# Multi-layer attention and feed-forward network with split float32r matmuls

A Trainium2 kernel in Tile, and a series of changes to it. Each change is traced through the code, then its result is given.

The kernel runs a 512-token network with feature-major tiles of [128, 512]: a first mixer, a convolutional FFN, then layers of SwiGLU, mixer and per-layer embedding blocks. Each projection operand is split into float32r `hi` and `lo` parts, and `acc` adds three products in PSUM. Projections are Python generators in a work queue; `later` and `result` defer row statistics and hold PSUM evacuations until the normalising tile `x.R` exists. Gate projections in the SwiGLU blocks may use `seven`, a seven-product block multiplication over sums made by `half_sums`. Tile derives semaphores from tile accesses, and tagged pools with a fixed number of slots bound which tiles live at once.

## The inputs

The reference program's inputs, by name, type and shape:

~~~text
x: float32 [1, 512, 1024]
norm_mix_g: float32 [1, 1024]
norm_ffn_g: float32 [1, 1024]
norm_final_g: float32 [1024]
w_in: float32 [1, 1024, 2988]
fox_b_f: float32 [1, 4]
t5_bias: float32 [32, 8]
w_gate: float32 [1, 4, 1024, 1024]
w_branch: float32 [1, 4, 256, 1024]
w_out: float32 [1, 1024, 1024]
w_up: float32 [1, 1024, 5632]
conv_w: float32 [1, 3, 5632]
conv_b: float32 [1, 5632]
w_down: float32 [1, 2816, 1024]
p_2: float32 [2, 1, 512, 256]
positions_2: int32 [1, 512]
ffn1_norm_2: float32 [2, 1024]
ffn1_w_gate_2: float32 [2, 1024, 2816]
ffn1_w_up_2: float32 [2, 1024, 2816]
ffn1_w_down_2: float32 [2, 2816, 1024]
mix_norm_2: float32 [2, 1024]
w_in_2: float32 [2, 1024, 3488]
mla_q_norm_2: float32 [2, 256]
mla_w_uq_2: float32 [2, 256, 384]
mla_kv_norm_2: float32 [2, 128]
mla_w_ukv_2: float32 [2, 128, 512]
sg_ln_2: float32 [2, 256]
sg_w_s_2: float32 [2, 4, 128, 128]
sg_b_s_2: float32 [2, 4, 128]
hg_lb_logits_2: float32 [2, 512]
hg_norm_2: float32 [2, 256]
ret_norm_2: float32 [2, 256]
w_out_2: float32 [2, 1024, 1024]
ffn2_norm_2: float32 [2, 1024]
ffn2_w_gate_2: float32 [2, 1024, 2816]
ffn2_w_up_2: float32 [2, 1024, 2816]
ffn2_w_down_2: float32 [2, 2816, 1024]
ple_norm_2: float32 [2, 1024]
ple_w_proj_2: float32 [2, 256, 1024]
ple_w_gate_2: float32 [2, 1024, 1024]
final_norm_2: float32 [1024]
~~~

## The kernel

This version passes the check below. Parts that the changes do not touch are left out, as marked.

~~~python
import math
from contextlib import ExitStack, contextmanager
import numpy as np
import concourse.bass as bass
import concourse.tile as tile
from concourse import mybir
from concourse.bass import AP
F32 = mybir.dt.float32
F32R = mybir.dt.float32r
BF16 = mybir.dt.bfloat16
I32 = mybir.dt.int32
U32 = mybir.dt.uint32
AF = mybir.ActivationFunctionType
OP = mybir.AluOpType
AX = mybir.AxisListType
P = 128
T = 512
NT = 4
D = 1024
KD = 8
FF = 2816
KF = 22
NEG = -1e30
TAKEN = -3e38
# ... lines 25 to 67 left out
PASS = 0.2134 / 512
CS, CE, AS, AE, WT = 0.0, 0.85, 0.0, 0.8, 180
FB, SK = {"W": 5, "P": 3}, 1
FS = dict(W=18, G=8, Y=4, A=16)
AO = 8
BO = {"W": 6, "P": 2}
DRAM, DRAM1 = True, True
MBK = {"W": 2, "P1": 3, "P2": 3}
MW, MQ, MV = 10, 8, "hq"
BR = True
BP, LP = {"W": 6, "P": 2}, True
POW, MP = 2, 0
LOW = 200
KEEP = 2
EARLY = 3
LATE = 5.0, 8.0
FF_SLOTS = dict(U=16, S=16, B=16, V4=4)
THIRDS = (0, 1, 2, 3), (4, 5, 6, 7), (8, 9, 10)
BESIDE = 0, 0, 1, 0, 1, 0, 0
MA, MB, YN = 13, 13, 8
RAW, SPL = 3, 3
AHEAD, EVAC, BEHIND = 1000, -1000, 1000
class Work:
    def __init__(self, gen):
        self.gen, self.done = gen, False
class Stream:
    def __init__(self, gen, n, start, end, lane=""):
        self.gen, self.n, self.start, self.end, self.lane = gen, n, start, end, lane
        self.blocked = None
        self.at = 0.0
    def time(self):
        return self.start + (self.end - self.start) * self.at / self.n
class Scale:
    def __init__(self, R=None, r=None):
        self.R, self.r = R, r
class Net:
    def __init__(self, ctx, tc, a):
        self.tc, self.nc, self.a = tc, tc.nc, a
        nc = tc.nc
        pool = lambda **k: ctx.enter_context(tc.tile_pool(**k))
# ... lines 108 to 128 left out
        self.ident = cp.tile([P, P], F32, name="ident")
        nc.sync.dma_start(self.ident, a["ident"])
        self.ones = cp.tile([P, 1], F32, name="ones")
        nc.vector.memset(self.ones, 1.0)
        self.mhalf = cp.tile([P, POW], F32, name="mhalf")
        nc.vector.memset(self.mhalf, -0.5)
        self.halfpi = cp.tile([P, 1], F32, name="halfpi")
        nc.vector.memset(self.halfpi, math.pi / 2)
        self.identb = cp.tile([P, P], BF16, name="identb")
        nc.vector.tensor_copy(self.identb, self.ident)
        self.identr = cp.tile([P, P], F32R, name="identr")
        nc.vector.tensor_copy(self.identr, self.ident)
    def push(self, gen, soon=False):
        w = Work(gen)
        self.queue.insert(1 if soon else len(self.queue), w)
        return w
# ... lines 145 to 161 left out
    def later(self, *items):
        self.late += [(self.clock + t, f) for t, f in items]
    def run_late(self, all=False):
        while self.late and (all or self.clock >= self.late[0][0]):
            self.late[0][1]()
            self.late.pop(0)
        if not self.late:
            for evac, j, p in self.held:
                evac(j, p)
            self.held = []
    def result(self, evac, j, p):
        if self.late:
            self.held.append((evac, j, p))
        else:
            evac(j, p)
    def need(self, *works):
        while not all(w.done for w in works):
            self.step()
        if self.held:
            self.run_late(True)
    def drain(self):
        while self.queue:
            self.step()
    def merge(self, streams, total, end):
        self.spent = 0.0
        live = list(streams)
        tc = self.tc
        for s in live:
            s.rank = tc.cur_priority
        self.rank = tc.cur_priority + EVAC
        while live:
            ready = [s for s in live if s.blocked is None or s.blocked()]
            if not ready:
                self.step()
                continue
            s = min(ready, key=Stream.time)
            if self.queue and self.spent / total * end < s.time():
                self.step()
                continue
            self.lane, tc.cur_priority = s.lane, s.rank
            try:
                s.blocked = next(s.gen)
                s.at += s.blocked is None
            except StopIteration:
                live.remove(s)
            self.lane, s.rank = "", tc.cur_priority
        self.drain()
        tc.cur_priority = max([self.rank] + [s.rank for s in streams])
        self.rank = None
    def nm(self, s):
        self.n += 1
        return f"{s}{self.n}"
    PLACE = {"h": "H", "mix": "H", "xh": "X", "xl": "X", "mh": "X", "ml": "X", "uh": "U", "ul": "U",
             "sxh": "S", "sxl": "S", "wb": "B", "wt4": "V4",
             "qk": "W", "V": "W", "rc": "W", "hq": "Q", "yh": "Y", "yl": "Y", "oh": "Y", "ol": "Y", "gate": "G"}
    SHORT = ("sv", "R", "sq", "g", "u", "hd", "cv", "rows", "out", "lv", "rst", "rt")
    def S(self, name="s", dt=F32):
        tag = self.PLACE.get(name, "T" if name in self.SHORT else "A" + self.lane)
        if tag not in self.slots:
            tag = "T"
        return self.pools[tag].tile([P, T], dt, name=self.nm(name), tag=tag, bufs=self.slots[tag])
    @contextmanager
    def phase(self, banks, **slots):
        pool = lambda **k: self.tc.tile_pool(name=self.nm("ph"), bufs=1, reuse_waits="tile", **k)
        with pool() as p, pool(space=bass.MemoryType.PSUM) as q:
            self.slots.update(slots)
            self.pools.update(dict.fromkeys(slots, p))
            self.banks, self.bank_pool = banks, q
            yield
        for t in slots:
            del self.slots[t], self.pools[t]
    def bank(self, tag, name):
        if tag not in self.banks:
            tag = next(t for t in ("P", "P2", "W") if t in self.banks)
        return self.bank_pool.tile([P, T], F32, name=self.nm(name), tag="b" + tag, bufs=self.banks[tag])
    def ps(self):
        return self.bank("P" + self.lane, "p")
    def wps(self):
        return self.bank(self.spare.pop(0) if self.spare else "W", "w")
    class Pair(list):
# ... lines 242 to 244 left out
    def pair(self, name):
        return self.Pair([self.S(name) for _ in range(2)])
    def act(self, group, *args, **kw):
        if group != self.group:
            self.group, self.before, self.members = group, self.members, []
            if group == "log":
                with self.after(self.before):
                    self.nc.scalar.preload_act_table_set("natural_log_exp_and_others")
        with self.after(self.before):
            self.members.append(self.nc.scalar.activation(*args, **kw).ins)
    @contextmanager
    def after(self, instructions):
        with ExitStack() as stack:
            for i in instructions[-40:]:
                stack.enter_context(self.tc.issue_after(i))
            yield
    def small(self, n, name="m"):
        return self.tp.tile([P, n], F32, name=self.nm(name), tag=f"t{n}")
    def copy(self, out, in_):
# ... lines 264 to 266 left out
        else:
            self.nc.vector.tensor_copy(out, in_)
    def split(self, src, hi, lo, scale=None):
        nc = self.nc
        if scale is None:
            nc.scalar.activation(hi, src, AF.Copy)
            nc.vector.tensor_tensor(lo, src, hi.bitcast(F32), op=OP.subtract)
        else:
            nc.scalar.activation(hi, src, AF.Copy, scale=scale)
            nc.vector.scalar_tensor_tensor(lo, src, scale, hi.bitcast(F32), op0=OP.mult, op1=OP.subtract)
    def wunit(self, W, k0, nk, segs, rep=1):
# ... lines 278 to 282 left out
        raw = self.rp.tile([P, 1024], F32, name=self.nm("raw"), tag="raw")
# ... lines 284 to 296 left out
        wh = self.wp.tile([P, 1024], F32R, name=self.nm("wh"), tag="wh")
        wl = self.wp.tile([P, 1024], F32R, name=self.nm("wl"), tag="wl")
# ... lines 299 to 310 left out
    def units(self, W, K, segs, rep=1):
        ncol = sum(n for _, n in segs) * rep
        step = max(1, min(K, 1024 // ncol))
        for k0 in range(0, K, step):
            nk = min(step, K - k0)
            yield k0, nk, self.wunit(W, k0, nk, segs, rep)
    def acc(self, out, wh, wl, xh, xl, first, last, swap=False, shared=False):
        mm, tc = self.nc.tensor.matmul, self.tc
        own = tc.cur_priority
        if self.filling:
            tc.cur_priority += BEHIND
        prod = ((wh, xl), (wl, xh), (wh, xh))
        for i, (w, x) in enumerate(prod):
            l, r = (x, w) if swap else (w, x)
            mm(out, l, r, start=first and i == 0, stop=last and i == 2, skip_group_check=shared)
        tc.cur_priority = own + 3
    def proj_a(self, W, K, segs, xh, xl, evac, rep=1, m=P, n=T):
        ncol = sum(n for _, n in segs) * rep
        nm = ncol // m
        ps = [self.wps() for _ in range(nm)]
        for k0, nk, (h, l) in self.units(W, K, segs, rep):
            for j in range(nm):
                for k in range(nk):
                    self.acc(ps[j][:m, :n], h[:, k, j * m:(j + 1) * m], l[:, k, j * m:(j + 1) * m],
                             xh[k0 + k], xl[k0 + k], k0 + k == 0, k0 + k == K - 1)
                if k0 + nk == K:
                    self.result(evac, j, ps[j])
                yield nk * 3 * n * PASS
    def proj_b(self, W, K, segs, xh, xl, evac):
        ncol = sum(n for _, n in segs)
        shared = ncol <= 256
        if shared:
            ps = [self.wps() for _ in range(2)]
            ps = [ps[t // 2][:, (t % 2) * 256:(t % 2) * 256 + ncol] for t in range(NT)]
        else:
            ps = [self.wps()[:, :ncol] for _ in range(NT)]
        for k0, nk, (h, l) in self.units(W, K, segs):
            for t in range(NT):
                for k in range(nk):
                    s = slice(t * P, (t + 1) * P)
                    self.acc(ps[t], h[:, k], l[:, k], xh[k0 + k][:, s], xl[k0 + k][:, s],
                             k0 + k == 0 and (not shared or t % 2 == 0), k0 + k == K - 1, swap=True, shared=shared)
                if k0 + nk == K:
                    self.result(evac, t, ps[t])
                yield nk * 3 * ncol * PASS
    def half_sums(self, x):
        nc, tt = self.nc, self.nc.vector.tensor_tensor
        out = [([], []) for _ in range(4)]
        for g in range(2):
            f = {}
            for k in (2 * g, 2 * g + 1, 2 * g + 4, 2 * g + 5):
                f[k] = self.S("uh")
                tt(f[k], x.hi[k].bitcast(F32), x.lo[k].bitcast(F32), op=OP.add)
            s = [self.S("uh") for _ in range(4)]
            for i in range(2):
                a, b = f[2 * g + i], f[2 * g + i + 4]
                one, two, c = slice(0, 256), slice(256, 512), slice(256 * i, 256 * i + 256)
                tt(s[0][:, c], a[:, two], b[:, two], op=OP.add)
                tt(s[1][:, c], s[0][:, c], a[:, one], op=OP.subtract)
                tt(s[2][:, c], a[:, one], a[:, two], op=OP.subtract)
                tt(s[3][:, c], b[:, one], s[1][:, c], op=OP.subtract)
            for t, (hi, lo) in zip(s, out):
                h, l = self.S("sxh", F32R), self.S("sxl", F32R)
                self.split(t, h, l)
                for y, z in ((hi, h), (lo, l)):
                    y += [z[:, :256], z[:, 256:]]
        return out
    def seven(self, W, c0, x, sums, evac):
        nc, tt = self.nc, self.nc.vector.tensor_tensor
        raw = []
        for k0 in (0, 4):
            t = self.rp.tile([P, 1024], F32, name=self.nm("raw"), tag="raw").rearrange("p (k c) -> p k c", k=4)
            nc.sync.dma_start(t, W[k0 * P:(k0 + 4) * P, c0:c0 + 256].rearrange("(k p) c -> p k c", p=P))
            raw += [t[:, :, :P], t[:, :, P:]]
        b11, b12, b21, b22 = raw
        both = [self.wp.tile([P, 1024], F32R, name=self.nm(n), tag=n) for n in ("wh", "wl")]
        four = lambda t: t.rearrange("p (k c) -> p k c", k=4)
        def minus(a, b):
            t = four(self.S("wt4"))
            tt(t, a, b, op=OP.subtract)
            return t
        def parts(src, at=None):
            if at is None:
                hi, lo = (four(self.S("wb", F32R)) for _ in range(2))
            else:
                hi, lo = (four(t[:, at * T:(at + 1) * T]) for t in both)
            self.split(src, hi, lo)
            return hi, lo
        one, two = slice(0, 256), slice(256, 512)
        cut = lambda k0, c: tuple([t[:, c] for t in y[k0:k0 + 4]] for y in (x.hi, x.lo))
        bank, other = self.wps(), self.wps()
        X, y, z, v = bank[:, one], bank[:, two], other[:, one], other[:, two]
        def product(out, b, a, first=False):
            for k in range(4):
                self.acc(out, b[0][:, k], b[1][:, k], a[0][k], a[1][k], first and k == 0, k == 3, shared=True)
            return 4 * 3 * 256 * PASS
        def keep(p):
            t = self.S("sv")
            nc.scalar.activation(t[:, one], p, AF.Copy)
            return t[:, one]
        time = product(X, parts(b11, 0), cut(0, one), True)
        p1 = keep(X)
        t1 = minus(b12, b11)
        yield time
        time = product(z, parts(t1), sums[0], True)
        p5 = keep(z)
        t2 = minus(b22, t1)
        yield time
        time = product(y, parts(t2), sums[1])
        tt(y, y, p1, op=OP.add)
        tt(z, y, p5, op=OP.add)
        yield time
        t3, t4 = minus(b22, b12), minus(b21, t2)
        yield product(X, parts(b21, 1), cut(4, one))
        time = product(y, parts(t3), sums[2])
        tt(v, y, p5, op=OP.add)
        yield time
        time = product(z, parts(b22), sums[3])
        evac(1, other)
        yield time
        time = product(y, parts(t4), cut(4, two))
        evac(0, bank)
        yield time
    def beside(self, long, short, at):
        for i, t in enumerate(long):
            yield t
            for _ in range(at[i]):
                yield next(short)
        yield from short
    def columns(self, parts, dma):
        nc = self.nc
        total = sum(ap.shape[0] for _, ap in parts)
        colt = self.cp.tile([P, total], F32, name=self.nm("colt"))
        at = 0
        groups = []
        for key, ap in parts:
            self.cols[key] = colt[:, at:at + ap.shape[0]]
            r = 0
            while r < ap.shape[0]:
                g, o = divmod(at + r, P)
                n = min(P - o, ap.shape[0] - r)
                if g == len(groups):
                    groups.append([])
                groups[g].append((o, ap[r:r + n]))
                r += n
            at += ap.shape[0]
        for g, items in enumerate(groups):
            t = self.S("rows")
            rows = min(P, total - g * P)
            for o, ap in items:
                dma(t[o:o + ap.shape[0], :P], ap)
            p = self.ps()
            nc.tensor.transpose(p[:, :rows], t[:rows, :P], self.ident[:rows, :rows])
            nc.vector.tensor_copy(colt[:, g * P:g * P + rows], p[:, :rows])
    def col(self, key, i=0):
        return self.cols[key][:, i:i + 1]
    class Next:
        def __init__(self, net, gain, scales=(None,)):
            self.net, self.gain, self.scales = net, gain, scales
            self.hi, self.lo = [None] * KD, [None] * KD
            self.acc = [None] * len(scales)
        def add(self, k, t):
            net, nc = self.net, self.net.nc
            if self.gain is not None:
                self.hi[k], self.lo[k] = net.S("xh", F32R), net.S("xl", F32R)
                net.split(t, self.hi[k], self.lo[k], self.gain(k))
            for i, scale in enumerate(self.scales):
                sq = net.S("sq")
                if scale is None:
                    nc.scalar.activation(sq, t, AF.Square)
                else:
                    nc.scalar.activation(sq, t, AF.Square, scale=scale(k))
                if self.acc[i] is None:
                    self.acc[i] = sq
                else:
                    nc.vector.tensor_tensor(self.acc[i], self.acc[i], sq, op=OP.add)
        def start(self, long=True):
            net = self.net
            def rows():
                self.r = net.rstd(net.token_sums(self.acc)[:, :NT], NT, D)
            def tile():
                self.R = net.broadcast(self.r)[0] if long else net.spread(self.r)
            net.later((LATE[0], rows), (LATE[1], tile))
            return self
    def next_norm(self, key, l=0):
        return self.Next(self, lambda k: self.col(key, 8 * l + k))
    def sumsq(self, tiles, name="sq"):
        nc = self.nc
        acc = None
# ... lines 500 to 531 left out
    def spread(self, r, name="R"):
        nc = self.nc
        hl = self.tp.tile([P, 4], F32R, name=self.nm("rh"), tag="rh"), self.tp.tile([P, 4], F32R, name=self.nm("rl"), tag="rl")
# ... lines 535 to 540 left out
        R = self.S(name)
        nc.scalar.activation(R, p, AF.Copy)
        return R
    def broadcast(self, r):
        nc = self.nc
        n = r.shape[1]
        p = self.ps()
        nc.tensor.transpose(p[:n, :P], r, self.ident)
        t = self.S("rt")[:n, :P]
        nc.vector.tensor_copy(t, p[:n, :P])
        d = self.dp.tile([n, P], F32, name=self.nm("rd"))
        nc.sync.dma_start(d, t)
        out = []
        for i in range(n // 4):
            out.append(self.S("R"))
            nc.sync.dma_start(out[i].rearrange("p (t c) -> p t c", t=4),
                              AP(d.tensor, d.offset + i * T, [[0, P], [P, 4], [1, P]]))
        return out
# ... lines 559 to 570 left out
    def enter(self):
# ... lines 572 to 585 left out
        self.xt = self.dp.tile([KD, P, T], F32, name="xt")
        def keep(k):
            xt.append(self.S("xt"))
            self.copy(xt[k], ps[k])
            nc.sync.dma_start(self.xt[k], xt[k])
# ... lines 591 to 604 left out
        for i in range(EARLY, 8):
            square(i % 4, i // 4)
        for k in range(KEEP, KD):
            keep(k)
        s2 = self.small(4, "s2")
        v = ss.rearrange("p (t j) -> p t j", j=2)
# ... lines 611 to 615 left out
        def tile():
            x.R = self.broadcast(r)[0] if DRAM1 else self.spread(r)
        self.later((LATE[0], tile))
        return x
    def t5_vectors(self):
        nc, a = self.nc, self.a
        hot = [self.S("hot") for _ in range(2)]
        tab = hot[1][:33, P:P + 8]
        nc.vector.memset(tab[32:], 1.0)
        nc.scalar.dma_start(tab[:32], a["t5_bias"])
        rows = self.dp.tile([8, 640], F32, name="t5rows")
        for t, c0, n in ((hot[0], 0, 512), (hot[1], 512, 128)):
            nc.scalar.dma_start(t[:32, :n], a["buckets"][:, c0:c0 + n])
            nc.scalar.dma_start(t[32:33, :n], a["future"][0:1, c0:c0 + n])
            p = self.ps()
            nc.tensor.matmul(p[:8, :n], tab, t[:33, :n], start=True, stop=True)
            v = self.S("vec")
            nc.vector.tensor_copy(v[:8, :n], p[:8, :n])
            nc.scalar.dma_start(rows[:, c0:c0 + n], v[:8, :n])
        self.vec = []
        for h in range(8):
            d = self.dp.tile([P, 640], F32, name=f"vec{h}")
            self.vec.append(d)
            nc.scalar.dma_start(d, rows[h:h + 1, :].to_broadcast([P, 640]))
    def t5_tile(self, h):
        z = self.S("z")
        v = self.vec[h]
        self.nc.scalar.dma_start(z, AP(v.tensor, v.offset + 127, [[639, P], [1, T]]))
        return z
    def first_consts(self):
        t = self.S("first")
        self.nc.sync.dma_start(t, self.a["first"])
        self.upper = t[:, :P]
        neg = self.S("neg", F32R)
# ... lines 650 to 652 left out
        self.strictb = self.cp.tile([P, P], BF16, name="strictb")
        self.nc.vector.tensor_copy(self.strictb, t[:, 2 * P:3 * P])
        self.causalb = self.cp.tile([P, P], BF16, name="causalb")
        self.nc.vector.tensor_copy(self.causalb, t[:, 3 * P:])
        self.causal = t[:, 3 * P:]
        self.onesq = self.cp.tile([P, P], F32, name="onesq")
# ... lines 659 to 661 left out
        def evac(j, p):
            t = self.S(name)
            if scale == 1.0:
                nc.vector.tensor_tensor(t[:m], p[:m], x.R[:m], op=OP.mult)
            else:
                nc.vector.scalar_tensor_tensor(t[:m], p[:m], scale, x.R[:m], op0=OP.mult, op1=OP.mult)
            out.append(t)
        return evac
    def stacks(self, x, scale, out, keys=None):
        nc = self.nc
        def evac(j, p):
            t, hi = self.S("qkt"), self.S("qkh", F32R)
            lo = self.S("qkl", F32R)
            if scale == 1.0:
                nc.vector.tensor_tensor(t, p, x.R, op=OP.mult)
            else:
                nc.vector.scalar_tensor_tensor(t, p, scale, x.R, op0=OP.mult, op1=OP.mult)
            self.split(t, hi, lo)
            out.extend(self.stack(hi, lo if keys is None else hi))
            if keys is not None:
                keys.extend(self.stack(lo, lo))
        return evac
    def stack(self, hi, other, name="qk"):
        out = []
        for i in range(2):
# ... lines 687 to 691 left out
        return out
    def dot(self, out, l, r, low, swap=False):
        mm = self.nc.tensor.matmul
        mm(out, l, r, start=True, stop=True)
        l, r = (low, r) if swap else (l, low)
        mm(out, l, r, start=False, stop=True, skip_group_check=True)
    def softmax_columns(self, mm, add, V, out, masked=False, group="exp", skew=1):
        nc = self.nc
        def weights(h, t, sums):
            n = (t + 1) * P
            p = self.ps()
# ... lines 703 to 739 left out
        def finish(O, sums):
# ... lines 741 to 746 left out
            d = self.dp.tile([8, P], F32, name=self.nm("rd"))
            nc.sync.dma_start(d, t)
            R = self.S("vr")
# ... lines 750 to 775 left out
        def mm(h, t, p, n):
            self.dot(p[:, :n], q[h][:, t * P:(t + 1) * P], k[h][:, :n], low[h][:, :n])
        return mm
    def value_parts(self, p, r, name="V"):
# ... lines 780 to 785 left out
        return both
    def heads_in(self, W, c0, x, more=(), extra=None):
        q, k, low, V = [], [], [], []
        def evac(t, p):
            r = x.r[:, t:t + 1]
            if more:
                if t == 0:
                    V.extend(self.pair("V"))
                self.nc.scalar.activation(V[t], p[:, :256], AF.Copy, scale=r)
                extra(t, p[:, 256:])
                return
            V.append(self.value_parts(p, r))
        def values():
            yield from self.proj_b(W, KD, [(c0 + 512, 256), *more], x.hi, x.lo, evac)
        def work():
            yield from self.proj_a(W, KD, [(c0, 256)], x.hi, x.lo, self.stacks(x, 0.125, q))
            yield from self.proj_a(W, KD, [(c0 + 256, 256)], x.hi, x.lo, self.stacks(x, 1.0, k, low))
            if not more:
                yield from values()
# ... lines 805 to 870 left out
    def forget_rows(self, c):
        nc = self.nc
        p = self.ps()
        for t in range(NT):
            nc.tensor.transpose(p[:4, t * P:(t + 1) * P], c[:, t * 4:t * 4 + 4], self.ident)
        ct = self.S("ct")
        nc.vector.tensor_scalar_mul(ct[:4], p[:4], -1.0)
        self.sums = self.dp.tile([4, T], F32, name="sums")
        nc.sync.dma_start(self.sums, ct[:4])
# ... lines 880 to 909 left out
    def gate(self, i, x, G):
        nc, W = self.nc, self.a["w_gate"][0, i]
        for mp in range(4):
            def evac(j, p):
                t = self.S("gate")
                nc.vector.tensor_tensor(t, p, x.R, op=OP.mult)
                G.append(t)
            yield from self.proj_a(W, KD, [(mp * 256, 256)], x.hi, x.lo, evac)
# ... lines 918 to 920 left out
            def evac(j, p):
                m = mp * 4 + j
                if mixed[m] is None:
                    mixed[m] = self.S("mix")
                    nc.vector.scalar_tensor_tensor(mixed[m], G[m], 1.0, p, op0=OP.add, op1=OP.mult)
                else:
                    nc.vector.scalar_tensor_tensor(G[m], G[m], 1.0, p, op0=OP.add, op1=OP.mult)
                    nc.gpsimd.tensor_tensor(mixed[m], mixed[m], G[m], op=OP.add)
            yield from self.proj_a(W, 2, [(mp * 512, 512)], *o, evac)
    def first_mixer(self, x, nxt, keep=None):
        nc, a = self.nc, self.a
        W = a["w_in"][0]
# ... lines 933 to 965 left out
        iq = self.pools["W"].tile([P, 8, 384], F32R, name="iq", tag="iq", bufs=1)
# ... lines 967 to 970 left out
        G = [[] for _ in range(4)]
# ... lines 972 to 974 left out
        fx, *qkv_fx = self.heads_in(W, 1536, x)
        fx = self.push(fx())
        self.push(self.proj_a(W, KD, [(2308, 256)], x.hi, x.lo, self.stacks(x, 0.125, dq)))
        ds = self.push(self.proj_a(W, KD, [(2564, 128)], x.hi, x.lo, evac_d))
        mixed = [None] * KD
        value = lambda V: lambda hh, s: V[s][:, hh * P:hh * P + P]
        def ready(i, o, name):
            if keep is not None:
                keep(name, o)
            self.need(gates[i])
            for t in G[i]:
                self.act("exp", t, t, AF.Tanh, scale=0.5)
            self.push(self.branch(i, G[i], o, mixed), soon=True)
            if i < 3:
                gates.append(self.push(self.gate(i + 1, x, G[i + 1])))
        sel = [None] * NT
        def attention():
            self.t5_vectors()
            self.forget_rows(self.forget_sums(index[:, :, 40:]))
            self.need(sb)
            o = [], []
            yield from self.stick_breaking(*qkv_sb, o)
            ready(0, o, "o_sb")
            self.load_columns()
            self.need(mb)
            q, k, low, V = qkv_mb
            z = [self.t5_tile(i) for i in range(4)]
            o = [], []
            yield from self.softmax_columns(self.qk(q, k, low), lambda hh, t: z[hh][:, 384 - P * t:512], value(V), o, skew=SK)
            ready(1, o, "o_mb")
            self.need(fx)
            q, k, low, V = qkv_fx
            cb = [self.forget_tile(i) for i in range(4)]
            o = [], []
            yield from self.softmax_columns(self.qk(q, k, low), lambda hh, t: cb[hh][:, :(t + 1) * P], value(V), o, masked=True, skew=SK)
            ready(2, o, "o_fx")
            self.need(ds)
            z = [self.t5_tile(4 + i) for i in range(4)]
            def add(hh, t):
                zz = z[hh][:, 384 - P * t:512]
                if t == 0:
                    return zz
                n = (t + 1) * P
                s = self.S("zs")
                nc.gpsimd.tensor_tensor(s[:, :n], zz, sel[t][:, :n], op=OP.add)
                return s[:, :n]
            o = [], []
            yield from self.softmax_columns(self.qk(dq, [dk] * 4, [dl] * 4), add,
                                            lambda hh, s: dv[0][:, s * P:(s + 1) * P], o, skew=SK)
            ready(3, o, "o_ds")
# ... lines 1025 to 1041 left out
        return h
    def residual(self, W, K, xh, xl, h, factor=1.0, width=256, nxt=None):
        nc = self.nc
        for c0 in range(0, D, width):
            def evac(j, p, c0=c0):
                t = h[c0 // P + j]
                if factor == 1.0:
                    nc.vector.tensor_tensor(t, t, p, op=OP.add)
                else:
                    nc.vector.scalar_tensor_tensor(t, p, factor, t, op0=OP.mult, op1=OP.add)
                if nxt is not None:
                    nxt.add(c0 // P + j, t)
            yield from self.proj_a(W, K, [(c0, width)], xh, xl, evac)
    def conv_ffn(self, h, norm, nxt):
        nc, a = self.nc, self.a
        with self.phase({"W": 8}, U=44):
            self.conv_hidden(h, norm.start(), nxt)
    def conv_hidden(self, h, x, nxt):
        nc = self.nc
        uh, ul = [], []
        W = self.a["w_up"][0]
        for mp in range(11):
            res = {}
            for part in range(2):
                def evac(j, p, mp=mp, part=part, res=res):
                    m = mp * 2 + j
                    c = part * KF + m
                    t, u = self.S("hd"), self.S("cv")
                    nc.vector.tensor_tensor(t, p, x.R, op=OP.mult)
                    nc.scalar.activation(u, t, AF.Identity, bias=self.col("conv_b", c), scale=self.col("conv_w", 88 + c))
                    nc.vector.scalar_tensor_tensor(u[:, 1:], t[:, :T - 1], self.col("conv_w", 44 + c), u[:, 1:], op0=OP.mult, op1=OP.add)
                    nc.vector.scalar_tensor_tensor(u[:, 2:], t[:, :T - 2], self.col("conv_w", c), u[:, 2:], op0=OP.mult, op1=OP.add)
                    res[part, j] = u
# ... lines 1075 to 1088 left out
    def next_between(self):
        c = self.cp.tile([P, 8], F32, name="cc")
        self.nc.vector.tensor_tensor(c, self.cols["norm_final_g"], self.cols["ffn1_norm"][:, :8], op=OP.mult)
        return self.Next(self, lambda k: c[:, k:k + 1], (None, lambda k: self.col("norm_final_g", k)))
    def between(self, h, norm):
        nc = self.nc
        def rows():
            p = self.token_sums(norm.acc)
            r1 = self.rstd(p[:, :NT], NT, D)
            sq = self.small(4, "sq")
            nc.vector.tensor_tensor(sq, r1, r1, op=OP.mult)
            nc.vector.tensor_tensor(sq, p[:, NT:2 * NT], sq, op=OP.mult)
            norm.both = self.small(8, "rr")
            nc.vector.tensor_tensor(norm.both[:, :4], r1, self.rstd(sq, NT, D), op=OP.mult)
            nc.vector.tensor_copy(norm.both[:, 4:], r1)
        def tile():
            norm.R, R1 = self.broadcast(norm.both)
            for k, t in enumerate(h):
                nc.vector.scalar_tensor_tensor(t, t, self.col("norm_final_g", k), R1, op0=OP.mult, op1=OP.mult)
        self.later((LATE[0], rows), (LATE[1], tile))
        return norm
    def swiglu(self, h, norm, which, l, nxt):
        with self.phase({"W": 8}, **FF_SLOTS):
            self.swiglu_hidden(h, norm(), which, l, nxt)
    def swiglu_hidden(self, h, x, which, l, nxt):
        nc, a = self.nc, self.a
        Wg, Wu, Wd = (a[f"{which}_w_{n}_2"][l] for n in ("gate", "up", "down"))
        uh, ul = [None] * KF, [None] * KF
        def work(mp, sums):
            g = [None] * 2
            def evac_g(j, p):
                g[j] = self.S("g")
                nc.vector.tensor_tensor(g[j], p, x.R, op=OP.mult)
                self.act("silu", g[j], g[j], AF.Silu)
            def evac_u(j, p):
                u, m = self.S("u"), mp * 2 + j
                nc.vector.tensor_tensor(u, p, x.R, op=OP.mult)
                nc.vector.tensor_tensor(u, u, g[j], op=OP.mult)
                uh[m], ul[m] = self.S("uh", F32R), self.S("ul", F32R)
                self.split(u, uh[m], ul[m])
            up = self.proj_a(Wu, KD, [(mp * 256, 256)], x.hi, x.lo, evac_u)
            if sums is None:
                yield from self.proj_a(Wg, KD, [(mp * 256, 256)], x.hi, x.lo, evac_g)
                yield from up
            else:
                yield from self.beside(self.seven(Wg, mp * 256, x, sums, evac_g), up, BESIDE)
        sums = None
        for third in THIRDS:
            for mp in third:
                self.push(work(mp, sums))
                self.drain()
                if sums is None:
                    if self.held:
                        self.run_late(True)
                    sums = self.half_sums(x)
            k = slice(third[0] * 2, third[-1] * 2 + 2)
            self.push(self.residual(Wd[k.start * P:k.stop * P], k.stop - k.start, uh[k], ul[k], h, 0.5,
                                    nxt=nxt if third is THIRDS[-1] else None))
            self.drain()
    def layer_consts(self):
        t = self.S("layer")
        n = self.a["layer"].shape[1]
        self.nc.sync.dma_start(t[:, :n], self.a["layer"])
        return {"upper": t[:, :128], "inv": t[:, 128:130], "sign": t[:, 130:132]}
    def rope_tables(self, c):
        nc = self.nc
        pi32 = self.S("pos")
        src = self.a["positions_2"]
        ip = self.S("ip", I32)
        nc.scalar.dma_start(ip, src[0:1, :].to_broadcast([P, T]))
        nc.vector.tensor_copy(pi32, ip)
        self.rope = self.dp.tile([4, P, T], F32, name="rope")
        parts = []
        rest = 2 * math.pi
        for bits in (2.0 ** -5, 2.0 ** -13, 2.0 ** -21):
            v = math.floor(rest / bits) * bits
            parts.append(v)
            rest -= v
        parts.append(float(np.float32(rest)))
# ... lines 1168 to 1186 left out
    def lower_bounds(self):
# ... lines 1188 to 1191 left out
        for l in range(2):
            self.lb.append(self.cp.tile([P, 4], F32, name=f"lb{l}"))
            self.omlb.append(self.cp.tile([P, 4], F32, name=f"omlb{l}"))
# ... lines 1195 to 1210 left out
    def row(self, ap):
        t = self.S("row")
        self.nc.scalar.dma_start(t[:, :256], ap.unsqueeze(0).to_broadcast([P, 256]))
        return t[:, :256]
    def gated_norm(self, O, gate, gain, centred):
        nc = self.nc
        ms = self.small(16, "gm")
# ... lines 1218 to 1239 left out
        return self.Pair(O)
    def rows_in(self, W, c0, x, name="V", more=(), extra=None):
        nc = self.nc
        out = []
        def evac(t, p):
            if t == 0:
                pair = self.pair(name)
                out.extend(pair)
                out.append(pair.full)
            nc.scalar.activation(out[t], p[:, :256], AF.Copy, scale=x.r[:, t:t + 1])
            if more:
                extra(t, p[:, 256:])
        return self.push(self.proj_b(W, KD, [(c0, 256), *more], x.hi, x.lo, evac)), out
    def tiles_in(self, W, c0, x, m=P, n=256, name="qk", then=None):
        out = []
        make = self.to_tiles(x, 1.0, out, m, name)
        def evac(j, p):
            make(j, p)
            if then:
                then(out[j])
        return self.push(self.proj_a(W, KD, [(c0, n)], x.hi, x.lo, evac, m=m)), out
    def hgrn(self, env, l, c):
# ... lines 1262 to 1268 left out
        for pr in range(2):
            (wf, F), (wq, Q) = env["f"][pr], env["q"][pr]
            self.need(wf, wq)
            K = []
# ... lines 1273 to 1281 left out
            B = []
# ... lines 1283 to 1295 left out
    def hgrn_head(self, h, kk, q, b64, b128, hv_work, Of, masks):
# ... lines 1297 to 1368 left out
        yield
    def rotate(self, t, cos, sin, half, rows, to=None):
        nc = self.nc
        u = self.S("u")
# ... lines 1373 to 1427 left out
    def mla(self, env, l, c):
# ... lines 1429 to 1447 left out
        def evac(j, p):
            mul = nc.vector.scalar_tensor_tensor
            if j == 2:
                mul(turned, p, 96 ** -0.5, Rq, op0=OP.mult, op1=OP.mult)
                return
            for i in range(2):
                rows = slice(64 * i, 64 * i + 64)
                q.append(self.S("mq"))
                mul(q[-1][:64], p[rows], 96 ** -0.5, Rq[rows], op0=OP.mult, op1=OP.mult)
# ... lines 1457 to 1467 left out
        V = []
# ... lines 1469 to 1484 left out
        O = [], []
# ... lines 1486 to 1488 left out
    def spatial(self, env, l, c):
# ... lines 1490 to 1523 left out
        Y = self.pair("Y")
# ... lines 1525 to 1534 left out
        env["yb"] = Y
    def mixer(self, h, l, norm, nxt, keep=None):
        with self.phase(MBK, W=MW, Q=MQ, Y=YN, A1=MA, A2=MB):
            self.mixer_parts(h, l, norm, nxt, keep)
    def mixer_parts(self, h, l, norm, nxt, keep):
        nc, a = self.nc, self.a
        W = a["w_in_2"][l]
# ... lines 1542 to 1561 left out
        env["q"].append(tin(1184, name="hq"))
        def more(at):
            if at == "half":
                turn = self.load_rope(0, "rc"), self.load_rope(1, "rc")
# ... lines 1566 to 1574 left out
        def part(name, y):
            if name != "a":
                y = self.to_ktiles(y)
            if keep is not None:
                keep(f"y{l}{name}", y)
            ready[name] = y
            pair = "ac" if name in "ac" else "bd"
            if all(n in ready for n in pair):
                rows = tuple(a["w_out_2"][l][256 * "abcd".index(n):][:256] for n in pair)
                hi, lo = ([t for n in pair for t in ready[n][i]] for i in range(2))
                self.push(self.residual(rows, 4, hi, lo, h, nxt=nxt if len(ready) == 4 else None))
        def parts(*names):
            if not c:
                c.update(self.layer_consts())
            for name in names:
                yield from getattr(self, {"a": "mla", "b": "spatial", "c": "hgrn", "d": "retention"}[name])(env, l, c)
                part(name, env.pop("y" + name))
        self.merge([Stream(parts("c", "b"), 42, CS, CE, "1"), Stream(parts("a", "d"), 45, AS, AE, "2")], WT, 1.0)
    def ple(self, h, l, norm, nxt):
        with self.phase(BP, Y=4, A=8):
            self.ple_terms(h, l, norm.start(LP), nxt)
    def ple_in(self, l):
        pin = self.pair("pin")
        for t in range(NT):
            self.nc.sync.dma_start(pin[t], self.a["p_2"][l, 0, t * P:(t + 1) * P, :])
        return self.to_ktiles(pin)
    def ple_terms(self, h, l, x, nxt):
        nc, a = self.nc, self.a
        ph, pl = self.ple_in(l)
        for mp in range(4):
            g = []
            def evac_g(j, p, g=g):
                t = self.S("g")
                nc.vector.tensor_tensor(t, p, x.R, op=OP.mult)
                self.act("silu", t, t, AF.Tanh, scale=0.5)
                g.append(t)
            def evac_p(j, p, mp=mp, g=g):
                t = h[mp * 2 + j]
                nc.vector.scalar_tensor_tensor(g[j], g[j], 1.0, p, op0=OP.add, op1=OP.mult)
                nc.vector.scalar_tensor_tensor(t, g[j], 0.5, t, op0=OP.mult, op1=OP.add)
                nxt.add(mp * 2 + j, t)
            self.push(self.proj_a(a["ple_w_gate_2"][l], KD, [(mp * 256, 256)], x.hi, x.lo, evac_g))
            self.push(self.proj_a(a["ple_w_proj_2"][l], 2, [(mp * 256, 256)], ph, pl, evac_p))
            self.drain()
    def ple_out(self, h, l, norm, out):
        with self.phase(BO, Y=4, A=AO):
            x = norm.start(False)
# ... lines 1622 to 1626 left out
    def ple_half(self, h, l, x, ph, pl, out, half, before):
        nc = self.nc
        N = T // 2
# ... lines 1630 to 1632 left out
        for mp in range(4):
            g = []
            def evac_g(j, p, g=g):
                t = self.S("g")
                nc.vector.tensor_tensor(t[:, :N], p[:, :N], x.R[:, s], op=OP.mult)
                self.act("silu", t[:, :N], t[:, :N], AF.Tanh, scale=0.5)
                g.append(t)
            def evac_p(j, p, mp=mp, g=g):
                k = mp * 2 + j
                t, y = g[j][:, :N], h[k][:, s]
# ... lines 1643 to 1680 left out
    def load_columns(self):
        a = self.a
        v = lambda ap: ap.rearrange("(n p) -> n p", p=P)
        m = lambda ap: ap.rearrange("l (n p) -> (l n) p", p=P)
        self.columns([
            ("norm_ffn_g", m(a["norm_ffn_g"])), ("norm_final_g", v(a["norm_final_g"])),
            ("ffn1_norm", m(a["ffn1_norm_2"])), ("mix_norm", m(a["mix_norm_2"])), ("ffn2_norm", m(a["ffn2_norm_2"])),
            ("ple_norm", m(a["ple_norm_2"])), ("final_norm", v(a["final_norm_2"])),
            ("conv_b", m(a["conv_b"])), ("conv_w", a["conv_w"][0].rearrange("j (n p) -> (j n) p", p=P)),
            ("mla_q_norm", m(a["mla_q_norm_2"])), ("mla_kv_norm", m(a["mla_kv_norm_2"])),
            ("hg_lb_logits", m(a["hg_lb_logits_2"])), ("sg_b_s", a["sg_b_s_2"].rearrange("l h t -> (l h) t")),
        ], self.nc.sync.dma_start)
# ... lines 1693 to 1713 left out
_INS = [
# ... lines 1715 to 1720 left out
def kernel(**inputs):
# ... lines 1722 to 1727 left out
    for name, v in {**given, **shape_constants()}.items():
        arrays[f"in_{name}_dram"] = v
        aps[name] = nc.dram_tensor(f"in_{name}_dram", v.shape, mybir.dt.from_np(v.dtype), kind="ExternalInput").ap()
    out = nc.dram_tensor("out_0_dram", (1, T, D), F32, kind="ExternalOutput").ap()
# ... lines 1732 to 1736 left out
~~~

## The check

Each version is built for the chip and then run in the instruction-level simulator with its race detector on. The run must end, and the outputs must be finite and agree with the reference within bounds. A version can fail by a data race (a PSUM bank conflict among them), a semaphore race, a deadlock, NaN or inf, wrong values, a read of memory that it has not written, or a refusal by the build. The simulator fills memory that was never written with NaN and refuses most reads of bytes that still belong to an earlier tile. Tile gives a tile its slot at its first write; tiles of one tag take their slots in the order in which the code first writes them, while other ready work may be reordered; a deadlock over slots is found when the kernel is built.

## Change 1, to the kernel above

~~~diff
--- before.py
+++ after.py
@@ -84,6 +84,8 @@
 FF_SLOTS = dict(U=16, S=16, B=16, V4=4)
 THIRDS = (0, 1, 2, 3), (4, 5, 6, 7), (8, 9, 10)
 BESIDE = 0, 0, 1, 0, 1, 0, 0
+BOTH = 0, 0, 3, 0, 2, 0, 0
+PLAIN, UP = 3, (4, 6, 8, 10)
 MA, MB, YN = 13, 13, 8
 RAW, SPL = 3, 3
 AHEAD, EVAC, BEHIND = 1000, -1000, 1000
@@ -353,14 +355,18 @@
                 if k0 + nk == K:
                     self.result(evac, t, ps[t])
                 yield nk * 3 * ncol * PASS
-    def half_sums(self, x):
+    def half_sums(self, x, after):
         nc, tt = self.nc, self.nc.vector.tensor_tensor
         out = [([], []) for _ in range(4)]
         for g in range(2):
             f = {}
             for k in (2 * g, 2 * g + 1, 2 * g + 4, 2 * g + 5):
                 f[k] = self.S("uh")
-                tt(f[k], x.hi[k].bitcast(F32), x.lo[k].bitcast(F32), op=OP.add)
+                with self.after(after):
+                    if x.src:
+                        nc.scalar.activation(f[k], x.src[k], AF.Copy, scale=x.gain(k))
+                    else:
+                        tt(f[k], x.hi[k].bitcast(F32), x.lo[k].bitcast(F32), op=OP.add)
             s = [self.S("uh") for _ in range(4)]
             for i in range(2):
                 a, b = f[2 * g + i], f[2 * g + i + 4]
@@ -408,27 +414,30 @@
             t = self.S("sv")
             nc.scalar.activation(t[:, one], p, AF.Copy)
             return t[:, one]
-        time = product(X, parts(b11, 0), cut(0, one), True)
+        t1 = minus(b12, b11)
+        B11, T1 = parts(b11, 0), parts(t1)
+        t2 = minus(b22, t1)
+        T2, B21 = parts(t2), parts(b21, 1)
+        T3, B22 = parts(minus(b22, b12)), parts(b22)
+        T4 = parts(minus(b21, t2))
+        time = product(X, B11, cut(0, one), True)
         p1 = keep(X)
-        t1 = minus(b12, b11)
         yield time
-        time = product(z, parts(t1), sums[0], True)
+        time = product(z, T1, sums[0], True)
         p5 = keep(z)
-        t2 = minus(b22, t1)
         yield time
-        time = product(y, parts(t2), sums[1])
+        time = product(y, T2, sums[1])
         tt(y, y, p1, op=OP.add)
         tt(z, y, p5, op=OP.add)
         yield time
-        t3, t4 = minus(b22, b12), minus(b21, t2)
-        yield product(X, parts(b21, 1), cut(4, one))
-        time = product(y, parts(t3), sums[2])
+        yield product(X, B21, cut(4, one))
+        time = product(y, T3, sums[2])
         tt(v, y, p5, op=OP.add)
         yield time
-        time = product(z, parts(b22), sums[3])
+        time = product(z, B22, sums[3])
         evac(1, other)
         yield time
-        time = product(y, parts(t4), cut(4, two))
+        time = product(y, T4, cut(4, two))
         evac(0, bank)
         yield time
     def beside(self, long, short, at):
@@ -469,8 +478,10 @@
             self.net, self.gain, self.scales = net, gain, scales
             self.hi, self.lo = [None] * KD, [None] * KD
             self.acc = [None] * len(scales)
+            self.src = [None] * KD
         def add(self, k, t):
             net, nc = self.net, self.net.nc
+            self.src[k] = t
             if self.gain is not None:
                 self.hi[k], self.lo[k] = net.S("xh", F32R), net.S("xl", F32R)
                 net.split(t, self.hi[k], self.lo[k], self.gain(k))
@@ -1105,46 +1116,36 @@
             norm.R, R1 = self.broadcast(norm.both)
             for k, t in enumerate(h):
                 nc.vector.scalar_tensor_tensor(t, t, self.col("norm_final_g", k), R1, op0=OP.mult, op1=OP.mult)
+        norm.src = None
         self.later((LATE[0], rows), (LATE[1], tile))
         return norm
     def swiglu(self, h, norm, which, l, nxt):
-        with self.phase({"W": 8}, **FF_SLOTS):
+        with self.phase({"W": 8}, U=44):
             self.swiglu_hidden(h, norm(), which, l, nxt)
     def swiglu_hidden(self, h, x, which, l, nxt):
         nc, a = self.nc, self.a
         Wg, Wu, Wd = (a[f"{which}_w_{n}_2"][l] for n in ("gate", "up", "down"))
-        uh, ul = [None] * KF, [None] * KF
-        def work(mp, sums):
-            g = [None] * 2
-            def evac_g(j, p):
-                g[j] = self.S("g")
-                nc.vector.tensor_tensor(g[j], p, x.R, op=OP.mult)
-                self.act("silu", g[j], g[j], AF.Silu)
-            def evac_u(j, p):
-                u, m = self.S("u"), mp * 2 + j
+        uh, ul = [], []
+        for mp in range(11):
+            g = []
+            def evac_g(j, p, g=g):
+                t = self.S("g")
+                nc.vector.tensor_tensor(t, p, x.R, op=OP.mult)
+                self.act("silu", t, t, AF.Silu)
+                g.append(t)
+            def evac_u(j, p, g=g):
+                u = self.S("u")
                 nc.vector.tensor_tensor(u, p, x.R, op=OP.mult)
                 nc.vector.tensor_tensor(u, u, g[j], op=OP.mult)
-                uh[m], ul[m] = self.S("uh", F32R), self.S("ul", F32R)
-                self.split(u, uh[m], ul[m])
-            up = self.proj_a(Wu, KD, [(mp * 256, 256)], x.hi, x.lo, evac_u)
-            if sums is None:
-                yield from self.proj_a(Wg, KD, [(mp * 256, 256)], x.hi, x.lo, evac_g)
-                yield from up
-            else:
-                yield from self.beside(self.seven(Wg, mp * 256, x, sums, evac_g), up, BESIDE)
-        sums = None
-        for third in THIRDS:
-            for mp in third:
-                self.push(work(mp, sums))
-                self.drain()
-                if sums is None:
-                    if self.held:
-                        self.run_late(True)
-                    sums = self.half_sums(x)
-            k = slice(third[0] * 2, third[-1] * 2 + 2)
-            self.push(self.residual(Wd[k.start * P:k.stop * P], k.stop - k.start, uh[k], ul[k], h, 0.5,
-                                    nxt=nxt if third is THIRDS[-1] else None))
+                hi, lo = self.S("uh", F32R), self.S("ul", F32R)
+                self.split(u, hi, lo)
+                uh.append(hi)
+                ul.append(lo)
+            self.push(self.proj_a(Wg, KD, [(mp * 256, 256)], x.hi, x.lo, evac_g))
+            self.push(self.proj_a(Wu, KD, [(mp * 256, 256)], x.hi, x.lo, evac_u))
             self.drain()
+        self.push(self.residual(Wd, KF, uh, ul, h, 0.5, nxt=nxt))
+        self.drain()
     def layer_consts(self):
         t = self.S("layer")
         n = self.a["layer"].shape[1]
~~~

The change drops the `seven`/`half_sums` path from the SwiGLU blocks, which now run plain `proj_a` for all eleven column groups and one `residual` over all of `KF`, with 44 `U` slots. Two things are to be checked: whether every `uh` and `ul` tile keeps its slot until `residual` has read it, and whether each `evac_u` finds `x.R` and its `g[j]` already made.

Each `evac_u` call writes one `uh` and one `ul`; two calls in each of eleven groups make 22 + 22 = 44 tiles of tag `U`, and `self.phase({"W": 8}, U=44)` gives that tag 44 slots. `residual` makes four passes over `c0`, each reading all `KF` = 22 pairs, so every tile stays until the last pass. `half_sums`, the other user of `uh` here, is not called. No 45th tile is asked for, so none waits.

Evacuations pass through `result`, which appends to `self.held` while `self.late` is not empty. `run_late` pops `rows`, then `tile`, and calls the held ones in order only once that list is empty, so each evacuation follows the setting of `x.R`. The entries fall due 5.0 and 8.0 after the call of `later`, while one group's two projections yield 8 × 2.56 = 20.5.

`Wg` is pushed before `Wu`, each hands over j = 0 then 1, and `g=g` binds the group's own list. `g[j]` therefore exists before its `evac_u`.

Verdict: it passes the check.

Result: the version passed the check.

## Change 2, to the kernel above

~~~diff
--- before.py
+++ after.py
@@ -84,6 +84,8 @@
 FF_SLOTS = dict(U=16, S=16, B=16, V4=4)
 THIRDS = (0, 1, 2, 3), (4, 5, 6, 7), (8, 9, 10)
 BESIDE = 0, 0, 1, 0, 1, 0, 0
+BOTH = 0, 0, 3, 0, 2, 0, 0
+PLAIN, UP = 3, (4, 6, 8, 10)
 MA, MB, YN = 13, 13, 8
 RAW, SPL = 3, 3
 AHEAD, EVAC, BEHIND = 1000, -1000, 1000
@@ -353,14 +355,18 @@
                 if k0 + nk == K:
                     self.result(evac, t, ps[t])
                 yield nk * 3 * ncol * PASS
-    def half_sums(self, x):
+    def half_sums(self, x, after):
         nc, tt = self.nc, self.nc.vector.tensor_tensor
         out = [([], []) for _ in range(4)]
         for g in range(2):
             f = {}
             for k in (2 * g, 2 * g + 1, 2 * g + 4, 2 * g + 5):
                 f[k] = self.S("uh")
-                tt(f[k], x.hi[k].bitcast(F32), x.lo[k].bitcast(F32), op=OP.add)
+                with self.after(after):
+                    if x.src:
+                        nc.scalar.activation(f[k], x.src[k], AF.Copy, scale=x.gain(k))
+                    else:
+                        tt(f[k], x.hi[k].bitcast(F32), x.lo[k].bitcast(F32), op=OP.add)
             s = [self.S("uh") for _ in range(4)]
             for i in range(2):
                 a, b = f[2 * g + i], f[2 * g + i + 4]
@@ -408,27 +414,30 @@
             t = self.S("sv")
             nc.scalar.activation(t[:, one], p, AF.Copy)
             return t[:, one]
-        time = product(X, parts(b11, 0), cut(0, one), True)
+        t1 = minus(b12, b11)
+        B11, T1 = parts(b11, 0), parts(t1)
+        t2 = minus(b22, t1)
+        T2, B21 = parts(t2), parts(b21, 1)
+        T3, B22 = parts(minus(b22, b12)), parts(b22)
+        T4 = parts(minus(b21, t2))
+        time = product(X, B11, cut(0, one), True)
         p1 = keep(X)
-        t1 = minus(b12, b11)
         yield time
-        time = product(z, parts(t1), sums[0], True)
+        time = product(z, T1, sums[0], True)
         p5 = keep(z)
-        t2 = minus(b22, t1)
         yield time
-        time = product(y, parts(t2), sums[1])
+        time = product(y, T2, sums[1])
         tt(y, y, p1, op=OP.add)
         tt(z, y, p5, op=OP.add)
         yield time
-        t3, t4 = minus(b22, b12), minus(b21, t2)
-        yield product(X, parts(b21, 1), cut(4, one))
-        time = product(y, parts(t3), sums[2])
+        yield product(X, B21, cut(4, one))
+        time = product(y, T3, sums[2])
         tt(v, y, p5, op=OP.add)
         yield time
-        time = product(z, parts(b22), sums[3])
+        time = product(z, B22, sums[3])
         evac(1, other)
         yield time
-        time = product(y, parts(t4), cut(4, two))
+        time = product(y, T4, cut(4, two))
         evac(0, bank)
         yield time
     def beside(self, long, short, at):
@@ -469,8 +478,10 @@
             self.net, self.gain, self.scales = net, gain, scales
             self.hi, self.lo = [None] * KD, [None] * KD
             self.acc = [None] * len(scales)
+            self.src = [None] * KD
         def add(self, k, t):
             net, nc = self.net, self.net.nc
+            self.src[k] = t
             if self.gain is not None:
                 self.hi[k], self.lo[k] = net.S("xh", F32R), net.S("xl", F32R)
                 net.split(t, self.hi[k], self.lo[k], self.gain(k))
@@ -996,6 +1007,7 @@
             yield from self.stick_breaking(*qkv_sb, o)
             ready(0, o, "o_sb")
             self.load_columns()
+            self.t5_vectors()
             self.need(mb)
             q, k, low, V = qkv_mb
             z = [self.t5_tile(i) for i in range(4)]
@@ -1105,6 +1117,7 @@
             norm.R, R1 = self.broadcast(norm.both)
             for k, t in enumerate(h):
                 nc.vector.scalar_tensor_tensor(t, t, self.col("norm_final_g", k), R1, op0=OP.mult, op1=OP.mult)
+        norm.src = None
         self.later((LATE[0], rows), (LATE[1], tile))
         return norm
     def swiglu(self, h, norm, which, l, nxt):
@@ -1114,11 +1127,12 @@
         nc, a = self.nc, self.a
         Wg, Wu, Wd = (a[f"{which}_w_{n}_2"][l] for n in ("gate", "up", "down"))
         uh, ul = [None] * KF, [None] * KF
+        first = []
         def work(mp, sums):
             g = [None] * 2
             def evac_g(j, p):
                 g[j] = self.S("g")
-                nc.vector.tensor_tensor(g[j], p, x.R, op=OP.mult)
+                first.append(nc.vector.tensor_tensor(g[j], p, x.R, op=OP.mult).ins)
                 self.act("silu", g[j], g[j], AF.Silu)
             def evac_u(j, p):
                 u, m = self.S("u"), mp * 2 + j
@@ -1127,20 +1141,23 @@
                 uh[m], ul[m] = self.S("uh", F32R), self.S("ul", F32R)
                 self.split(u, uh[m], ul[m])
             up = self.proj_a(Wu, KD, [(mp * 256, 256)], x.hi, x.lo, evac_u)
+            at = BESIDE
+            if sums and mp in UP:
+                up, at = self.seven(Wu, mp * 256, x, sums, evac_u), BOTH
             if sums is None:
                 yield from self.proj_a(Wg, KD, [(mp * 256, 256)], x.hi, x.lo, evac_g)
                 yield from up
             else:
-                yield from self.beside(self.seven(Wg, mp * 256, x, sums, evac_g), up, BESIDE)
+                yield from self.beside(self.seven(Wg, mp * 256, x, sums, evac_g), up, at)
         sums = None
         for third in THIRDS:
             for mp in third:
                 self.push(work(mp, sums))
                 self.drain()
-                if sums is None:
-                    if self.held:
-                        self.run_late(True)
-                    sums = self.half_sums(x)
+                if mp == PLAIN - 2:
+                    made = self.half_sums(x, first[:1])
+                if mp == PLAIN - 1:
+                    sums = made
             k = slice(third[0] * 2, third[-1] * 2 + 2)
             self.push(self.residual(Wd[k.start * P:k.stop * P], k.stop - k.start, uh[k], ul[k], h, 0.5,
                                     nxt=nxt if third is THIRDS[-1] else None))
~~~

The change prepares `seven`'s weight parts up front, runs some up projections through `seven` too, makes `half_sums` later and from `x.src`, and adds a `t5_vectors` call. Two things are to be checked: whether the `wb` tiles of two interleaved `seven` generators can always get their 16 `B` slots, and whether `x.src` times `x.gain` equals the operand held in `x.hi` and `x.lo`.

`seven` now makes all parts before its first product: `T1`, `T2`, `T3`, `B22` and `T4` take two `wb` tiles each, ten in all, while `B11` and `B21` lie in `wh` and `wl`. Under `BOTH` the up generator starts after the gate's third yield, when the products with `T1` and `T2` are already issued. Gate's ten and up's first six fill the 16 `B` slots. The last four take the slots of the gate's `T1` and `T2`, whose readers stand earlier and need none of up's tiles. The next group starts after every product of both, so no wait points at later work.

`add` stores `t` and calls `split` with `gain(k)`: `hi` is the scaled tile rounded, `lo` the scaled tile minus `hi`. Their sum is `x.src[k]` times `x.gain(k)` up to the rounding of `lo`. `half_sums` runs after `mp` 1, while `residual` first alters `h` after `mp` 3. By then `uh` and `ul` hold eight of the 16 `U` slots, and each pass over `g` in `half_sums` needs the other eight, which readers in the same pass release. `between` rescales `h` in place, but its `norm.src = None` selects the `x.hi` plus `x.lo` branch. The added `t5_vectors` call rebuilds `self.vec` from the same inputs before the first printed `t5_tile`, and the last readers of its `hot` and `vec` tiles are inside it.

Verdict: it passes the check.

Result: the version passed the check.

## Change 3, on top of change 1

~~~diff
--- before.py
+++ after.py
@@ -81,11 +81,6 @@
 KEEP = 2
 EARLY = 3
 LATE = 5.0, 8.0
-FF_SLOTS = dict(U=16, S=16, B=16, V4=4)
-THIRDS = (0, 1, 2, 3), (4, 5, 6, 7), (8, 9, 10)
-BESIDE = 0, 0, 1, 0, 1, 0, 0
-BOTH = 0, 0, 3, 0, 2, 0, 0
-PLAIN, UP = 3, (4, 6, 8, 10)
 MA, MB, YN = 13, 13, 8
 RAW, SPL = 3, 3
 AHEAD, EVAC, BEHIND = 1000, -1000, 1000
@@ -214,9 +209,8 @@
         self.n += 1
         return f"{s}{self.n}"
     PLACE = {"h": "H", "mix": "H", "xh": "X", "xl": "X", "mh": "X", "ml": "X", "uh": "U", "ul": "U",
-             "sxh": "S", "sxl": "S", "wb": "B", "wt4": "V4",
              "qk": "W", "V": "W", "rc": "W", "hq": "Q", "yh": "Y", "yl": "Y", "oh": "Y", "ol": "Y", "gate": "G"}
-    SHORT = ("sv", "R", "sq", "g", "u", "hd", "cv", "rows", "out", "lv", "rst", "rt")
+    SHORT = ("R", "sq", "g", "u", "hd", "cv", "rows", "out", "lv", "rst", "rt")
     def S(self, name="s", dt=F32):
         tag = self.PLACE.get(name, "T" if name in self.SHORT else "A" + self.lane)
         if tag not in self.slots:
@@ -355,97 +349,6 @@
                 if k0 + nk == K:
                     self.result(evac, t, ps[t])
                 yield nk * 3 * ncol * PASS
-    def half_sums(self, x, after):
-        nc, tt = self.nc, self.nc.vector.tensor_tensor
-        out = [([], []) for _ in range(4)]
-        for g in range(2):
-            f = {}
-            for k in (2 * g, 2 * g + 1, 2 * g + 4, 2 * g + 5):
-                f[k] = self.S("uh")
-                with self.after(after):
-                    if x.src:
-                        nc.scalar.activation(f[k], x.src[k], AF.Copy, scale=x.gain(k))
-                    else:
-                        tt(f[k], x.hi[k].bitcast(F32), x.lo[k].bitcast(F32), op=OP.add)
-            s = [self.S("uh") for _ in range(4)]
-            for i in range(2):
-                a, b = f[2 * g + i], f[2 * g + i + 4]
-                one, two, c = slice(0, 256), slice(256, 512), slice(256 * i, 256 * i + 256)
-                tt(s[0][:, c], a[:, two], b[:, two], op=OP.add)
-                tt(s[1][:, c], s[0][:, c], a[:, one], op=OP.subtract)
-                tt(s[2][:, c], a[:, one], a[:, two], op=OP.subtract)
-                tt(s[3][:, c], b[:, one], s[1][:, c], op=OP.subtract)
-            for t, (hi, lo) in zip(s, out):
-                h, l = self.S("sxh", F32R), self.S("sxl", F32R)
-                self.split(t, h, l)
-                for y, z in ((hi, h), (lo, l)):
-                    y += [z[:, :256], z[:, 256:]]
-        return out
-    def seven(self, W, c0, x, sums, evac):
-        nc, tt = self.nc, self.nc.vector.tensor_tensor
-        raw = []
-        for k0 in (0, 4):
-            t = self.rp.tile([P, 1024], F32, name=self.nm("raw"), tag="raw").rearrange("p (k c) -> p k c", k=4)
-            nc.sync.dma_start(t, W[k0 * P:(k0 + 4) * P, c0:c0 + 256].rearrange("(k p) c -> p k c", p=P))
-            raw += [t[:, :, :P], t[:, :, P:]]
-        b11, b12, b21, b22 = raw
-        both = [self.wp.tile([P, 1024], F32R, name=self.nm(n), tag=n) for n in ("wh", "wl")]
-        four = lambda t: t.rearrange("p (k c) -> p k c", k=4)
-        def minus(a, b):
-            t = four(self.S("wt4"))
-            tt(t, a, b, op=OP.subtract)
-            return t
-        def parts(src, at=None):
-            if at is None:
-                hi, lo = (four(self.S("wb", F32R)) for _ in range(2))
-            else:
-                hi, lo = (four(t[:, at * T:(at + 1) * T]) for t in both)
-            self.split(src, hi, lo)
-            return hi, lo
-        one, two = slice(0, 256), slice(256, 512)
-        cut = lambda k0, c: tuple([t[:, c] for t in y[k0:k0 + 4]] for y in (x.hi, x.lo))
-        bank, other = self.wps(), self.wps()
-        X, y, z, v = bank[:, one], bank[:, two], other[:, one], other[:, two]
-        def product(out, b, a, first=False):
-            for k in range(4):
-                self.acc(out, b[0][:, k], b[1][:, k], a[0][k], a[1][k], first and k == 0, k == 3, shared=True)
-            return 4 * 3 * 256 * PASS
-        def keep(p):
-            t = self.S("sv")
-            nc.scalar.activation(t[:, one], p, AF.Copy)
-            return t[:, one]
-        t1 = minus(b12, b11)
-        B11, T1 = parts(b11, 0), parts(t1)
-        t2 = minus(b22, t1)
-        T2, B21 = parts(t2), parts(b21, 1)
-        T3, B22 = parts(minus(b22, b12)), parts(b22)
-        T4 = parts(minus(b21, t2))
-        time = product(X, B11, cut(0, one), True)
-        p1 = keep(X)
-        yield time
-        time = product(z, T1, sums[0], True)
-        p5 = keep(z)
-        yield time
-        time = product(y, T2, sums[1])
-        tt(y, y, p1, op=OP.add)
-        tt(z, y, p5, op=OP.add)
-        yield time
-        yield product(X, B21, cut(4, one))
-        time = product(y, T3, sums[2])
-        tt(v, y, p5, op=OP.add)
-        yield time
-        time = product(z, B22, sums[3])
-        evac(1, other)
-        yield time
-        time = product(y, T4, cut(4, two))
-        evac(0, bank)
-        yield time
-    def beside(self, long, short, at):
-        for i, t in enumerate(long):
-            yield t
-            for _ in range(at[i]):
-                yield next(short)
-        yield from short
     def columns(self, parts, dma):
         nc = self.nc
         total = sum(ap.shape[0] for _, ap in parts)
@@ -478,10 +381,8 @@
             self.net, self.gain, self.scales = net, gain, scales
             self.hi, self.lo = [None] * KD, [None] * KD
             self.acc = [None] * len(scales)
-            self.src = [None] * KD
         def add(self, k, t):
             net, nc = self.net, self.net.nc
-            self.src[k] = t
             if self.gain is not None:
                 self.hi[k], self.lo[k] = net.S("xh", F32R), net.S("xl", F32R)
                 net.split(t, self.hi[k], self.lo[k], self.gain(k))
@@ -1000,13 +901,13 @@
                 gates.append(self.push(self.gate(i + 1, x, G[i + 1])))
         sel = [None] * NT
         def attention():
-            self.t5_vectors()
             self.forget_rows(self.forget_sums(index[:, :, 40:]))
             self.need(sb)
             o = [], []
             yield from self.stick_breaking(*qkv_sb, o)
             ready(0, o, "o_sb")
             self.load_columns()
+            self.t5_vectors()
             self.need(mb)
             q, k, low, V = qkv_mb
             z = [self.t5_tile(i) for i in range(4)]
@@ -1116,7 +1017,6 @@
             norm.R, R1 = self.broadcast(norm.both)
             for k, t in enumerate(h):
                 nc.vector.scalar_tensor_tensor(t, t, self.col("norm_final_g", k), R1, op0=OP.mult, op1=OP.mult)
-        norm.src = None
         self.later((LATE[0], rows), (LATE[1], tile))
         return norm
     def swiglu(self, h, norm, which, l, nxt):
~~~

The change deletes `half_sums`, `seven`, `beside` and their constants, tags and `src` fields, and moves `t5_vectors` from the start of `attention` to just after `load_columns`. Two things are to be checked: whether no remaining code uses a deleted name or slot tag, and whether `t5_vectors` at its new place gets its slots and fills `self.vec` before the first `t5_tile`.

In the printed code only `half_sums` and `seven` call `S` with `sxh`, `sxl`, `wb`, `wt4` or `sv`, and only `half_sums` reads the field `x.src`. The version it starts from runs `swiglu` with `U=44` and plain `proj_a`, so it calls none of the three deleted functions and reads none of the deleted constants. The names still needed remain: `uh` and `ul` map to `U`, and `act` keeps `after`.

`t5_vectors` needs two `hot` tiles and one `vec` tile at a time, three slots of tag `"A" + self.lane`. Their last readers, the second matmul and the DMA into `rows`, are inside the function, so no release waits for later code. In the version it starts from, four `z` tiles of that same tag are taken just after this spot, behind `self.need(mb)`, and kept for the scores, so three slots can be had there.

The function appends eight entries to `self.vec` before `self.need(mb)`. The first printed `t5_tile` call, for `z`, comes after that line, so it finds its vector.

Verdict: it passes the check.

Result: the version passed the check.

## Change 4, on top of change 2

~~~diff
--- before.py
+++ after.py
@@ -1007,7 +1007,6 @@
             yield from self.stick_breaking(*qkv_sb, o)
             ready(0, o, "o_sb")
             self.load_columns()
-            self.t5_vectors()
             self.need(mb)
             q, k, low, V = qkv_mb
             z = [self.t5_tile(i) for i in range(4)]
@@ -1117,7 +1116,6 @@
             norm.R, R1 = self.broadcast(norm.both)
             for k, t in enumerate(h):
                 nc.vector.scalar_tensor_tensor(t, t, self.col("norm_final_g", k), R1, op0=OP.mult, op1=OP.mult)
-        norm.src = None
         self.later((LATE[0], rows), (LATE[1], tile))
         return norm
     def swiglu(self, h, norm, which, l, nxt):
~~~

The change removes the `t5_vectors` call after `load_columns`, leaving the one at the start of `attention`, and removes `norm.src = None` from `between`. Two things are to be checked: whether the remaining call fills `self.vec` before every `t5_tile` reads it, and whether the `h` tiles in `x.src` still hold the values behind `x.hi` and `x.lo` when `half_sums` reads them after `between`.

The call at the start of `attention` sets `self.vec` to eight entries, and every printed `t5_tile` call follows it in the same generator. That place holds with one call.

`residual` passes `t = h[c0 // P + j]` to `nxt.add`, so `src[k]` is the `h` tile itself, while `x.hi` and `x.lo` hold h · c, with c = `norm_final_g` · `ffn1_norm`. `tile` in `between` then overwrites each `h` tile with h · `norm_final_g` · `R1`. `half_sums` comes after `mp` 0 and 1: four projections of 4 × 2.56, 41 in all, against `LATE[1]` = 8.0, so `tile` has run.

`norm.src` is still a list, so `if x.src:` takes the activation. It reads the rescaled tile and yields h · c · `norm_final_g` · `R1`, off by the factor `norm_final_g` · `R1`. From `mp` 3 on, four of the seven products in `seven` use these sums and three use `cut` of the operand made before the rescaling. Their cross terms no longer cancel, and `evac_g` scales everything by `x.R`, so the gate values, and the outputs, are wrong though finite.

Verdict: it gives wrong values.

Result: the version gave wrong values.

~~~text
output 0 (1, 512, 1024): relative error 7.231e-01 (under 2e-2 is asked for); farthest at (0, 301, 493): -13.618644714355469 for 12.17000961303711
~~~
